# A change to a kernel

A Trainium2 kernel in raw Bass. Each change is traced through the code before it is run; then its result is given, and at the end why.

## The inputs

From the reference program:

~~~python
D_MODEL = 1024
BATCH = 1
SEQ = 512
DEPTH = 1
MEM_LEN = 256
HG_HEADS = 4
HG_KEY_DIM = 128
HG_VAL_DIM = 128
HG_KW = HG_HEADS * HG_KEY_DIM
HG_VW = HG_HEADS * HG_VAL_DIM
HG_CHUNK = 64
ATT_Q_HEADS = 8
ATT_KV_HEADS = 2
ATT_GROUP = ATT_Q_HEADS // ATT_KV_HEADS
ATT_HEAD_DIM = 64
ATT_QW = ATT_Q_HEADS * ATT_HEAD_DIM
ATT_KVW = ATT_KV_HEADS * ATT_HEAD_DIM
WINDOW = 128
ATT_BLOCK = 128
ROPE_THETA = 500000.0
ROT_DIM = ATT_HEAD_DIM // 4
MEM_HEADS = 4
MEM_HEAD_DIM = D_MODEL // MEM_HEADS
D_FF = 2816
CONV_WIDTH = 3
NORM_EPS = 1e-6
IN_SPLITS = (HG_KW, HG_KW, HG_KW, HG_VW, HG_VW, ATT_QW, ATT_KVW, ATT_KVW, D_MODEL, D_MODEL)
IN_COLS = sum(IN_SPLITS)
SPLIT_IDX = [int(c) for c in np.cumsum(IN_SPLITS)[:-1]]
CHUNK = 64
Q_BLOCK = 128
EPS = 1e-6
MLA_HEADS = 8
MLA_NOPE = 64
MLA_ROPE = 32
MLA_V = 64
MLA_Q_RANK = 384
MLA_KV_RANK = 256
ROPE_BASE = 10000.0
MLA_WIDTH = MLA_HEADS * MLA_V
DSA_HEADS = 8
DSA_HEAD_DIM = 64
DSA_WIDTH = DSA_HEADS * DSA_HEAD_DIM
def setup_inputs(seed=0):
    out = dict(first_inputs(seed))
    for name, value in second_inputs(seed + 1).items():
        if name != "x":
            out[name + "_2"] = value
    return out
def setup_inputs(seed=0):
    import zlib
    import numpy as np
    out = dict(_drawn_inputs(seed))
    spreads = {}
    factors = {'norm_mix': 4.625,
     'lower_bounds': 3.299,
     'hg_norm': 6.87,
     'attn_sink': 8.0,
     'norm_mem': 8.0,
     'norm_mem_kv': 8.0,
     'norm_ffn': 3.68,
     'conv_b': 8.0,
     'final_norm': 2.766,
     'norm_g_2': 4.432,
     'g_q_lat_2': 8.0,
     'g_kv_lat_2': 8.0}
    for name, (base, spread) in spreads.items():
        noise = np.random.default_rng([zlib.crc32(name.encode()), seed]).standard_normal(out[name].shape)
        drawn = base * np.exp(spread * noise) if base else spread * noise
        out[name] = __import__('jax').numpy.asarray(drawn.astype(out[name].dtype))
    for name, factor in factors.items():
        out[name] = (out[name] * factor).astype(out[name].dtype)
    return out
~~~

## The kernel

This version passes the check below. Parts that the changes do not touch are left out, as marked.

~~~python
from contextlib import ExitStack
import numpy as np
import concourse.bass as bass
from concourse import mybir
F32, F32R, I32 = mybir.dt.float32, mybir.dt.float32r, mybir.dt.int32
ACT = mybir.ActivationFunctionType
ALU = mybir.AluOpType
AX = mybir.AxisListType
P = 128
S = 512
ST = S // P
D = 1024
# ... lines 13 to 18 left out
HG_HEADS = 4
HG_SCALE = 128 ** -0.5
LEVELS = 7
HALF = P // 2
LQ = LEVELS * HALF
UNITS = ST + 1
# ... lines 25 to 85 left out
TURNED, _ = running([(f"head{h}", 1) for h in range(HG_HEADS)] + [("v_a", 1)] + [(f"mem{h}", 2) for h in range(MEM_HEADS)]
# ... lines 87 to 93 left out
KINDS = {
    "window": dict(heads=[0, 4, 1, 5, 2, 6, 3, 7], keys=band, per_round=8, banks=1, out="att"),
    "memory": dict(heads=list(range(MEM_HEADS)), keys=lambda i: (0, 2), per_round=4, banks=2, out="mem_out"),
    "mla": dict(heads=list(range(8)), keys=causal, per_round=8, banks=1, out="y_a"),
    "dsa": dict(heads=list(range(8)), keys=causal, per_round=8, banks=1, out="y_b"),
# ... lines 99 to 113 left out
CONST_R = [("Qf", LQ), ("Qb", LQ), ("Kf", LQ), ("Kb", LQ), ("Pf", P), ("Uf", P), ("Pb", P), ("Ub", P), ("all", P)]
# ... lines 115 to 119 left out
def build(nc, stream, xT, memT, pos, vecs, ident_d, const_r, const_a, const_d, sink_d, relb_d, gvec, outT):
    with ExitStack() as ctx:
# ... lines 122 to 155 left out
        qT = place("qT", [P, HG_HEADS, S])
        kk = place("kk", [P, 2, HG_HEADS, S])
# ... lines 158 to 287 left out
        f_made, lf_made, lf_turned, lh_made, lft_made, zero_one = (
            sem(n) for n in ("f_made", "lf_made", "lf_turned", "lh_made", "lft_made", "zero_one"))
        dec_done, exp_done, x_made, k_made = (sem(n) for n in ("dec_done", "exp_done", "x_made", "k_made"))
        kiz_made, kpz_made = sem("kiz_made"), sem("kpz_made")
        sc_done, masked, s_made = sem("sc_done"), sem("masked"), sem("s_made")
        cross_done, cross_out, o_done, o_out = (sem(n) for n in ("cross_done", "cross_out", "o_done", "o_out"))
# ... lines 294 to 333 left out
        def _(pe):
# ... lines 335 to 346 left out
                r = n_slot[0] % SPL
                n_slot[0] += 1
                pe.wait_ge(split_done, n_slot[0])
                return r
            def open_bank(g):
                if g >= 2:
                    out_of_bank(pe, g - 2)
                return bank(g % 2)
            def three(out, a, b, first, last):
                mm(out, a[0], b[0], start=first, stop=False)
                mm(out, a[0], b[1], start=False, stop=False)
                return mm(out, a[1], b[0], start=False, stop=last)
            def weight(r, j):
                return wH[:, r, P * j:P * j + P], wL[:, r, P * j:P * j + P]
            def parts(h, l, n):
                return [(h[:, k, :], l[:, k, :]) for k in range(n)]
            def project(stage, c0, n, xs, width=S, inputs=None):
                for c in range(c0, c0 + n):
                    out = open_bank(FIRST[stage] + c)[:, :width]
                    for k, x in enumerate(xs):
                        if k % BLK == 0:
                            r = open_slot()
                        if inputs is not None and c == c0:
                            pe.wait_ge(nl_made, SPLIT[inputs] + k + 1)
                        last = three(out, weight(r, k % BLK), x, k == 0, k == len(xs) - 1)
                        if k % BLK == BLK - 1 or k == len(xs) - 1:
                            last.then_inc(multiplied, 1)
            def turn_chunk(stage, raw, at, k, tiles=ST):
                out_of_bank(pe, FIRST[stage] + raw)
                out = open_bank(FIRST[stage] + at)
                for t in range(tiles):
                    cs = slice(P * t, P * t + P)
                    last = nc.tensor.transpose(out[:, cs], vraw[:, k % 2, cs], ident[:, :])
                last.then_inc(v_turned, 1)
            def values(stage, j):
                if j in RAW_AT:
                    project(stage, j, 1, n_parts)
                else:
                    c = TURN_AT.index(j)
                    turn_chunk(stage, RAW_AT[c], j, TURNED[stage] + c)
            def halves(stage, first, n_slots, k_n, xs, then=None):
                for s in range(n_slots):
                    g = FIRST[stage] + first(s)
                    r = open_slot()
                    for half in range(2):
                        out = open_bank(g + half)
                        for k in range(k_n):
                            last = three(out, weight(r, k_n * half + k), xs[k], k == 0, k == k_n - 1)
                    last.then_inc(multiplied, 1)
                    if then is not None:
                        then(s)
            def rotate(name, n, src, raw, perm):
                m = ROTATE[name] + n
                out_of_bank(pe, raw)
                if m >= 2:
                    pe.wait_ge(rot_used, m - 1)
                mm(bank(2 + m % 2), perm, src, start=True, stop=True).then_inc(rot_done, 1)
            def head_step(h, j):
                if j < 4:
                    project(f"head{h}", j, 1, n_parts, inputs="mix" if h + j == 0 else None)
                else:
                    turn_chunk(f"head{h}", 3, 4, TURNED[f"head{h}"])
            def recurrence(beside):
                def sums_of(out, d, i, m, first=True, last=True):
                    mm(out, lftH[:, d, i, :], m, start=first, stop=False)
                    return mm(out, lftL[:, d, i, :], m, start=False, stop=last)
                def turn_logs(h):
                    pe.wait_ge(lf_made, h + 1)
                    if h:
                        pe.wait_ge(exp_done, UNITS * h)
                    for d in range(2):
                        for i in range(ST):
                            cs = slice(P * i, P * i + P)
                            last = nc.tensor.transpose(bank(2 + d)[:, cs], lf[:, d, cs], ident[:, :])
# ... lines 421 to 428 stand in the diff
                        sums_of(bank(2)[:, cs], d, i, c_r("Pb" if d else "Pf"))
                        sums_of(bank(3)[:, cs], 1 - d, i, c_r("Uf" if d else "Ub"))
                        d = 0 if i >= 2 else 1
                        far = {3: 2, 0: 1}.get(i)
                        for b, dd, name in ((4, d, "Pb" if d else "Pf"), (5, 1 - d, "Uf" if d else "Ub")):
                            last = sums_of(bank(b)[:, cs], dd, i, c_r(name), last=far is None)
                            if far is not None:
                                last = sums_of(bank(b)[:, cs], dd, far, c_r("all"), first=False)
                    last.then_inc(dec_done, 1)
                def tile_decays(h, i):
                    if i == 1:
                        pe.wait_ge(cross_out, h + 1)
                    else:
                        pe.wait_ge(exp_done, UNITS * h + 1 + i)
                    for b, (d, name) in enumerate([(0, "Qf"), (1, "Qb"), (0, "Kf"), (1, "Kb")]):
                        last = sums_of(bank(2 + b)[:, :LQ], d, i, c_r(name, 0, LQ))
                    last.then_inc(dec_done, 1)
                def tile_scores(h, i):
                    n = ST * h + i
                    pe.wait_ge(x_made, UNITS * h + 2 + i)
                    if n:
                        pe.wait_ge(masked, n)
                    for l in range(LEVELS):
                        cs = slice(P * l, P * l + P)
                        mm(pair[3][:, cs], X[:, n % 2, 1, cs], X[:, n % 2, 0, cs], start=True, stop=True)
                    cs = slice(P * i, P * i + P)
                    if i == 0:
                        pe.wait_ge(k_made, h + 1)
                    mm(pair[3][:, P * LEVELS:], kfb[:, cs], qT[:, h, cs], start=True, stop=True).then_inc(sc_done, 1)
# ... lines 458 to 464 stand in the diff
                        mm(out[:, ts], E[:, b, 1, cs], E[:, b, 0, ts], start=True, stop=True)
                        far = slice(2 * P, 4 * P) if j < 2 else slice(0, 2 * P)
                        last = mm(out[:, far], E[:, b, 3, cs], E[:, b, 2, far], start=True, stop=True)
                    last.then_inc(cross_done, 1)
# ... lines 469 to 498 stand in the diff
                    if h:
                        pe.wait_ge(o_std, h)
                    mm(bank(7), ones[:, :], sq[:, h % 2, :], start=True, stop=True).then_inc(o_sum, 1)
            def attention(name, terms, value, probs, turned, beside=lambda x: None):
                kind = KINDS[name]
                units, u0, n = kind["units"], kind["first"], len(kind["units"])
                per, banks, k0 = kind["per_round"], kind["banks"], SPLIT[kind["out"]]
                def scores(x):
                    (h, i), u = units[x], u0 + x
                    a, b = kind["keys"](i)
                    if x >= 2:
                        pe.wait_ge(a_max, u - 1)
                    pairs = terms(h, i, slice(P * a, P * b))
                    for t, (w, m) in enumerate(pairs):
                        last = mm(bank(2 + u % 2)[:, :P * (b - a)], w, m, start=t == 0, stop=t == len(pairs) - 1)
                    last.then_inc(a_sc, 1)
                def turn_probs(x):
                    (h, i), u = units[x], u0 + x
                    a, b = kind["keys"](i)
                    pe.wait_ge(a_prob, u + 1)
                    if x >= 2:
                        pe.wait_ge(a_pt, u - 1)
                    for t in range(b - a):
                        cs = slice(P * t, P * t + P)
                        last = nc.tensor.transpose(bank(4 + u % 2)[:, cs], probs[:, u % 4, cs], ident[:, :])
                    last.then_inc(a_turn, 1)
                def weigh(j):
                    h = kind["heads"][j]
                    rnd = ST * j // per
                    pe.wait_ge(a_pt, u0 + ST * (j + 1))
                    ahead = 2 if banks == 1 else 1
                    if ST * j % per == 0 and rnd >= ahead:
                        pe.wait_ge(nt_made, k0 + banks * (rnd - ahead + 1))
                    for bk in range(banks):
                        out = bank(6 + (rnd % 2 if banks == 1 else bk))
                        for n_t, (t, qs) in enumerate(kind["serves"]):
                            w, rows = value(h, t, bk)
                            last = mm(out[rows, qs], w, turned[:, j % 2, t, qs], start=n_t == 0,
                                      stop=n_t == len(kind["serves"]) - 1)
                    last.then_inc(a_pv, 1)
                for x in range(n + PV_LAG):
                    if x < n:
                        scores(x)
                        beside(x)
                    if 0 <= x - TURN_LAG < n:
                        turn_probs(x - TURN_LAG)
                    y = x - PV_LAG
                    if y >= 0 and units[y][1] == ST - 1:
                        weigh(y // ST)
            def mix_step(stage, k, branch):
                if k % 4 < 2:
                    project(stage, k, 1, n_parts)
                    return
                half = k % 4 - 2
                out = open_bank(FIRST[stage] + k)
                if half == 0:
                    open_slot()
                r = (n_slot[0] - 1) % SPL
                for i in range(4):
                    last = three(out, weight(r, 4 * half + i), branch[i], i == 0, i == 3)
                if half == 1:
                    last.then_inc(multiplied, 1)
            def head_rows(h):
                return slice(64 * (h % 2), 64 * (h % 2) + 64)
            n_parts = parts(nH, nL, DC)
            pe.wait_ge(ones_set, 2)
            norm_sum("mix")
            pe.wait_ge(ld_a, 48)
            for j in range(5):
                head_step(0, j)
            pe.wait_ge(zero_one, 1)
            def head_beside(h, j):
                if h + 1 < HG_HEADS:
                    head_step(h + 1, j)
# ... lines 573 to 584 left out
            def window_terms(h, i, keys):
                rows = slice(64 * (h // 4), 64 * (h // 4) + 64)
                return [(qa[rows, h % 4, P * i:P * i + P], ka[rows, keys])]
# ... lines 588 to 621 left out
            def mem_terms(h, i, keys):
# ... lines 623 to 671 left out
            def mla_terms(h, i, keys):
                qs = slice(P * i, P * i + P)
                return [(qn[head_rows(h), h // 2, qs], kn[head_rows(h), h // 2, keys]),
                        (qp[:, h // 4, qs], kpz[:, h % 4, keys])]
# ... lines 676 to 683 left out
            def dsa_terms(h, i, keys):
                return [(qb[head_rows(h), h // 2, P * i:P * i + P], kb[head_rows(h), h // 2, keys])]
# ... lines 686 to 693 left out
        def _(act):
# ... lines 695 to 713 left out
                    A(sq[:, a % 2, :width] if c else sums[:, :width], x[:, c, :], ACT.Square).then_inc(sq_made, 1)
            def deviation(name, width=S):
                i = NORMS.index(name)
                act.wait_ge(sum_done, i + 1)
                if i:
                    act.wait_ge(r_made, i)
                A(std[:, :width], bank(7)[:, :width], ACT.Sqrt, scale=1.0 / (P * CHUNKS[name]), bias=EPS).then_inc(std_made, 1)
            def norm(name, x, ready):
                squares(name, x, ready)
                deviation(name)
            def raw_out(stage, at, k, width=S):
                copy_out(stage, at, vraw[:, k % 2, :width], lambda b: b[:, :width])
            def turned_out(stage, at, k, dst, width=S, scale=1.0, few=P):
                act.wait_ge(v_turned, k + 1)
                copy_out(stage, at, dst, lambda b: b[:, :width].rearrange("p (t k) -> p t k", k=P)[:, :, :few], scale)
            def values_out(stage, dst):
                for j in range(8):
                    if j in RAW_AT:
                        raw_out(stage, j, TURNED[stage] + RAW_AT.index(j))
                    else:
                        c = TURN_AT.index(j)
                        turned_out(stage, j, TURNED[stage] + c, dst[:, :, P * c:P * c + P])
            def high(name, c, dst, width=S):
                k = SPLIT[name] + c
                act.wait_ge(nt_made, k + 1)
                A(dst, nt[:, k % 2, :width], ACT.Copy).then_inc(nh_made, 1)
            def highs(name, dst, chunks, width=S):
                for c in range(chunks):
                    high(name, c, dst[:, c, :], width)
            def sigmoids(stage, n):
                for c in range(n):
                    b, _ = product(stage, c)
                    y = SILU[stage] + c
                    if c >= 2:
                        out_of_bank(act, FIRST[stage] + c - 2)
                    A(sgb[:, y % 2, :], b, ACT.Sigmoid).then_inc(sg_made, 1)
            def head_out(h, j):
                stage = f"head{h}"
                if j < 2:
                    b, free = product(stage, j)
                    A(kk[:, j, h, :], b, ACT.Sigmoid).then_inc(free, 1)
                elif j == 2:
                    b, _ = product(stage, j)
                    if h:
                        out_of_bank(act, FIRST[f"head{h - 1}"] + 2)
                    A(sgb[:, h % 2, :], b, ACT.Sigmoid).then_inc(sg_made, 1)
                elif j == 3:
                    raw_out(stage, 3, TURNED[stage])
                else:
                    turned_out(stage, 4, TURNED[stage], vr[:, :, P * h:P * h + P])
            def recurrence(beside):
                two = [x[:, :].rearrange("p (b t) -> p b t", b=2) for x in pair]
                def logs(h):
                    act.wait_ge(f_made, h + 1)
                    A(lf[:, :, :], lf[:, :, :], ACT.Ln).then_inc(lf_made, 1)
                def logs_high(h):
                    act.wait_ge(lf_turned, h + 1)
                    A(lftH[:, :, :, :].rearrange("p d t k -> p (d t k)"), pair[1][:, :], ACT.Copy).then_inc(lh_made, 1)
                def decays(n, width):
                    act.wait_ge(dec_done, n + 1)
                    if n >= 2:
                        act.wait_ge(x_made, n - 1)
                        if (n - 2) % UNITS == 0:
                            act.wait_ge(cross_done, (n - 2) // UNITS + 1)
                    for b in range(2):
                        last = A(E[:, n % 2, 2 * b:2 * b + 2, :width], two[1 + b][:, :, :width], ACT.Exp)
                    last.then_inc(exp_done, 1)
                def cross_copies(h):
                    act.wait_ge(cross_done, h + 1)
                    if h:
                        act.wait_ge(o_done, h)
                    for j in range(ST):
                        for a, b in ((0, P * j), (P * j + P, S)):
                            if b > a:
                                last = A(Sg[:, j, a:b], bank(2 + j)[:, a:b], ACT.Copy)
# ... lines 789 to 810 stand in the diff
                    act.wait_ge(o_out, h + 1)
                    if h >= 2:
                        act.wait_ge(o_sum, h - 1)
                    A(sq[:, h % 2, :], qT[:, h, :], ACT.Square).then_inc(o_sq, 1)
                    act.wait_ge(o_sum, h + 1)
                    A(E[:, 0, h, :], bank(7), ACT.Sqrt, scale=1.0 / P, bias=EPS).then_inc(o_std, 1)
            def attention(name, probs, turned, dst, sink=False, beside=lambda x: None):
                kind = KINDS[name]
                units, u0, n = kind["units"], kind["first"], len(kind["units"])
                per, banks = kind["per_round"], kind["banks"]
                for x in range(n + OUT_LAG + 2):
                    if x < n:
                        (h, i), u = units[x], u0 + x
                        a, b = kind["keys"](i)
                        st = stat[:, u % 4, :]
                        act.wait_ge(a_neg, u + 1)
                        if sink:
                            A(st[:, 3:4], sinks[:, h:h + 1], ACT.Exp, bias=st[:, 1:2])
                        px = probs[:, u % 4, :P * (b - a)]
                        A(px, px, ACT.Exp, bias=st[:, 1:2], accum_out=st[:, 2:3]).then_inc(a_exp, 1)
                        beside(x)
                    y = x - TURN_LAG
                    if 0 <= y < n:
                        (h, i), u = units[y], u0 + y
                        a, b = kind["keys"](i)
                        act.wait_ge(a_turn, u + 1)
                        j = y // ST
                        if i == 0 and j >= 2:
                            act.wait_ge(a_pv, kind["first_head"] + j - 1)
                        A(turned[:, j % 2, a:b, P * i:P * i + P],
                          bank(4 + u % 2)[:, :P * (b - a)].rearrange("p (t q) -> p t q", q=P), ACT.Copy).then_inc(a_pt, 1)
                    y = x - OUT_LAG - 1
                    if 0 <= y < n and y % per == per - 1:
                        for bk in range(banks):
                            c = (y // per) * banks + bk
                            high(kind["out"], c, dst[:, c, :])
            def mix_out(stage, k, sg, before=None):
                if k % 4 < 2:
                    c = 2 * (k // 4) + k % 4
                    y = 4 * (c // 2) + 2 + c % 2
                    if c >= 4:
                        out_of_bank(act, FIRST[stage] + y - 8)
                    elif before is not None:
                        out_of_bank(act, FIRST[before] + y + 8)
                    bk, free = product(stage, k)
                    A(sg[:, c % 4, :], bk, ACT.Sigmoid).then_inc(free, 1)
            def merge(stage, sg, dst, name, before):
                for k in range(16):
                    mix_out(stage, k, sg, before)
                    if k % 4 == 1 and k >= 4:
                        for c in (k // 2 - 2, k // 2 - 1):
                            high(name, c, dst[:, c, :])
                for c in (DC - 2, DC - 1):
                    high(name, c, dst[:, c, :])
            def residual(stage):
                return lambda c: out_of_bank(act, FIRST[stage] + c)
            act.dma_start(vec[:, :], vecs).then_inc(ld_vec, 16)
            act.dma_start(posi[:, :], pos.partition_broadcast(P)).then_inc(ld_pos, 16)
            act.dma_start(ident[:, :], ident_d).then_inc(ld_a, 16)
            act.dma_start(landing[:, :], const_r).then_inc(ld_r, 16)
            act.dma_start(sinks[:, :], sink_d.partition_broadcast(P)).then_inc(ld_a, 16)
            act.dma_start(cA[:, :], const_a).then_inc(ld_a, 16)
            act.wait_ge(lb_diff, 1)
            A(lbs[:, 16:32], lbs[:, 16:32], ACT.Exp).then_inc(lb_exp, 1)
            norm("mix", hT, lambda c: act.wait_ge(ld_x, 16 * DC // 2) if c == 0 else None)
            highs("mix", nH, DC)
            for j in range(5):
                head_out(0, j)
            act.wait_ge(angle_s, 1)
            A(sinA[:, :], sinA[:, :], ACT.Sin).then_inc(tables, 1)
            act.wait_ge(angle_c, 1)
            A(cosA[:, :], cosA[:, :], ACT.Sin, bias=float(np.pi / 2)).then_inc(tables, 1)
            def head_beside(h, j):
                if h + 1 < HG_HEADS:
                    head_out(h + 1, j)
# ... lines 886 to 896 left out
            attention("window", wx, wPT, attH, sink=True,
                      beside=lambda x: mix_out("rec_mix", x // 2, sgA) if x % 2 == 0 else None)
# ... lines 899 to 928 left out
            attention("memory", mx, mPT, moH, beside=mem_beside)
# ... lines 930 to 1008 left out
            attention("dsa", dx, dPT, ybH, beside=bias_beside)
# ... lines 1010 to 1019 left out
        def _(dve):
# ... lines 1021 to 1095 left out
                a = vec[:, VEC["lower"]:VEC["lower"] + 16].rearrange("p (d l h) -> p d l h", d=2, l=2)
                m = lbs[:, 0:8].rearrange("p (d h) -> p d h", d=2)
                e = lbs[:, 16:32].rearrange("p (d l h) -> p d l h", d=2, l=2)
                own(V.tensor_tensor(m, a[:, :, 0, :], a[:, :, 1, :], ALU.max))
                own(V.tensor_tensor(e[:, :, 0, :], a[:, :, 0, :], m, ALU.subtract))
                V.tensor_tensor(e[:, :, 1, :], a[:, :, 1, :], m, ALU.subtract).then_inc(lb_diff, 1)
                dve.wait_ge(lb_exp, 1)
                own(V.tensor_tensor(m, e[:, :, 0, :], e[:, :, 1, :], ALU.add))
                own(V.reciprocal(m, m))
                own(V.tensor_tensor(lbs[:, 32:40].rearrange("p (d h) -> p d h", d=2), e[:, :, 0, :], m, ALU.mult))
                own(V.tensor_scalar(lbs[:, 40:48], lbs[:, 32:40], -1.0, 1.0, ALU.mult, ALU.add))
                own(V.tensor_scalar(lbs[:, 48:56], lbs[:, 32:40], 1.0, None, ALU.subtract))
            def lb(which, d, h):
                i = 32 + 8 * which + 4 * d + h
                return lbs[:, i:i + 1]
            def recurrence():
                def forget(h):
                    for d in range(2):
                        out_of_bank(dve, FIRST[f"head{h}"] + d)
                        own(V.tensor_scalar(lf[:, d, :], kk[:, d, h, :], lb(1, d, h), lb(0, d, h), ALU.mult, ALU.add))
                    V.tensor_scalar(lf[:, :, :], lf[:, :, :], LN_FLOOR, None, ALU.max).then_inc(f_made, 1)
                def keys(h):
                    for d in range(2):
                        own(V.tensor_scalar(kk[:, d, h, :], kk[:, d, h, :], lb(2, d, h), lb(1, d, h), ALU.mult, ALU.add))
                    if h:
                        dve.wait_ge(sc_done, ST * h)
                    V.tensor_tensor(kfb[:, :], kk[:, 0, h, :], kk[:, 1, h, :], ALU.add).then_inc(k_made, 1)
                def cross(h):
                    n = UNITS * h
                    dve.wait_ge(exp_done, n + 1)
                    e = E[:, n % 2, :, :]
                    V.tensor_tensor(e[:, 0, :], e[:, 0, :], qT[:, h, :], ALU.mult)
                    V.tensor_tensor(e[:, 2, :], e[:, 2, :], qT[:, h, :], ALU.mult)
                    for b, view in ((1, "p (a two k) -> p two a k"), (3, "p (two a k) -> p two a k")):
                        for d in range(2):
                            x = e[:, b, :].rearrange(view, two=2, k=P)[:, d]
                            last = V.tensor_tensor(x, x, kk[:, d, h, :].rearrange(view, two=2, k=P)[:, d], ALU.mult)
                    last.then_inc(x_made, 1)
                def tile(h, i):
                    n, m = UNITS * h + 1 + i, ST * h + i
                    dve.wait_ge(exp_done, n + 1)
                    if m >= 2:
                        dve.wait_ge(sc_done, m - 1)
                    cs = slice(P * i, P * i + P)
                    for l in range(LEVELS):
                        c = 1 << l
                        def two(x):
                            return x.rearrange("p (b two c) -> p two b c", two=2, c=c)
                        ls, xs = slice(HALF * l, HALF * l + HALF), slice(P * l, P * l + P)
                        for kind, half, b, src in ((0, 1, 0, qT[:, h, cs]), (0, 0, 1, qT[:, h, cs]),
                                                   (1, 0, 2, kk[:, 0, h, cs]), (1, 1, 3, kk[:, 1, h, cs])):
                            last = V.tensor_tensor(two(X[:, m % 2, kind, xs])[:, half],
                                                   E[:, n % 2, b, ls].rearrange("p (b c) -> p b c", c=c),
                                                   two(src)[:, half], ALU.mult)
                    last.then_inc(x_made, 1)
                def select(h, i):
                    m = ST * h + i
                    dve.wait_ge(sc_done, m + 1)
                    if m:
                        dve.wait_ge(s_made, m)
                    V.tensor_tensor(lev[:, :, :], pair[3][:, :].rearrange("p (l t) -> p l t", l=8),
                                    c_a("level", 0, 8 * P).rearrange("p (l t) -> p l t", l=8),
                                    ALU.mult).then_inc(masked, 1)
                    dve.wait_ge(masked, m + 1)
                    if h and i == 0:
                        dve.wait_ge(o_done, h)
                    V.tensor_reduce(Sg[:, i, P * i:P * i + P], lev[:, :, :].rearrange("p l t -> p t l"),
                                    AX.X, ALU.add).then_inc(s_made, 1)
                def logs_low(h):
                    dve.wait_ge(lh_made, h + 1)
                    V.tensor_tensor(lftL[:, :, :, :].rearrange("p d t k -> p (d t k)"), pair[1][:, :],
                                    lftH[:, :, :, :].rearrange("p d t k -> p (d t k)").bitcast(F32),
                                    ALU.subtract).then_inc(lft_made, 1)
                def queries(h):
                    dve.wait_ge(sg_made, SILU["q_r"] + h + 1)
# ... lines 1171 to 1199 stand in the diff
                    V.scalar_tensor_tensor(out=qT[:, h, :], in0=qT[:, h, :], scalar=vcol("hg_norm", h), in1=E[:, 0, h, :],
                                           op0=ALU.mult, op1=ALU.mult).then_inc(o_norm, 1)
            def rotary_angles():
                dve.wait_ge(ld_pos, 16)
                own(V.tensor_copy(ang[:, :], posi[:, :]))
                own(V.tensor_scalar(ang[:, :], ang[:, :], vcol("inv_freq", 0), None, ALU.mult))
                pi = float(np.float32(3.1415925))
                for out, shift, lo, hi, done in ((sinA, 0.0, -pi, pi, angle_s),
                                                 (cosA, 0.25, -1.5 * np.pi + 1e-6, 0.5 * np.pi - 1e-6, angle_c)):
                    own(V.tensor_scalar(turn[:, :], ang[:, :], 1.0 / TWO_PI, shift, ALU.mult, ALU.add))
                    own(V.tensor_scalar(turn[:, :], turn[:, :], ROUND, None, ALU.add))
                    own(V.tensor_scalar(turn[:, :], turn[:, :], ROUND, None, ALU.subtract))
                    src = ang
                    for part in (PI_A, PI_B, PI_C):
                        own(V.scalar_tensor_tensor(out=out[:, :], in0=turn[:, :], scalar=-part, in1=src[:, :],
                                                   op0=ALU.mult, op1=ALU.add))
                        src = out
                    V.tensor_scalar(out[:, :], out[:, :], lo, hi, ALU.max, ALU.min).then_inc(done, 1)
            def attention(name, x_buf, scale, mask, hi, lo, bias=None, sink=False, gate=None,
                          beside=lambda x: None):
                kind = KINDS[name]
                units, u0, n = kind["units"], kind["first"], len(kind["units"])
                per, banks = kind["per_round"], kind["banks"]
                def row_max(x):
                    (h, i), u = units[x], u0 + x
                    a, b = kind["keys"](i)
                    w, st = P * (b - a), stat[:, u % 4, :]
                    dve.wait_ge(a_sc, u + 1)
                    if x >= 4:
                        dve.wait_ge(a_turn, u - 3)
                    sx, src, by = x_buf[:, u % 4, :w], bank(2 + u % 2)[:, :w], scale
                    if bias is not None:
                        own(V.scalar_tensor_tensor(out=sx, in0=src, scalar=scale, in1=bias(h, i),
                                                   op0=ALU.mult, op1=ALU.add))
                        src, by = sx, 1.0
                    V.tensor_tensor_reduce(out=sx, in0=src, in1=mask(i), scale=by, scalar=LOWEST, op0=ALU.add,
                                           op1=ALU.max, accum_out=st[:, 0:1]).then_inc(a_max, 1)
                    dve.wait_ge(a_max, u + 1)
                    if sink:
                        V.tensor_scalar(st[:, 1:2], st[:, 0:1], sinks[:, h:h + 1], -1.0, ALU.max, ALU.mult).then_inc(a_neg, 1)
                    else:
                        V.tensor_scalar(st[:, 1:2], st[:, 0:1], -1.0, None, ALU.mult).then_inc(a_neg, 1)
                def normalise(x):
                    (h, i), u = units[x], u0 + x
                    a, b = kind["keys"](i)
                    px, st = x_buf[:, u % 4, :P * (b - a)], stat[:, u % 4, :]
                    dve.wait_ge(a_exp, u + 1)
                    total = st[:, 2:3]
                    if sink:
                        own(V.tensor_tensor(st[:, 4:5], st[:, 2:3], st[:, 3:4], ALU.add))
                        total = st[:, 4:5]
                    own(V.reciprocal(st[:, 5:6], total))
                    V.tensor_scalar(px, px, st[:, 5:6], None, ALU.mult).then_inc(a_prob, 1)
                for x in range(n + OUT_LAG + 3):
                    if x < n:
                        row_max(x)
                    if 0 <= x - NORM_LAG < n:
                        normalise(x - NORM_LAG)
                    if x < n:
                        beside(x)
                    y = x - OUT_LAG
                    if 0 <= y < n and y % per == per - 1:
                        rnd = y // per
                        for bk in range(banks):
                            c = rnd * banks + bk
                            out = open_split(kind["out"], c)
                            dve.wait_ge(a_pv, kind["first_head"] + y // ST + 1)
                            src = bank(6 + (rnd % 2 if banks == 1 else bk))
                            if gate is None:
                                V.tensor_copy(out, src).then_inc(nt_made, 1)
                            else:
                                V.tensor_tensor(out, src, gate[:, c, :], ALU.mult).then_inc(nt_made, 1)
                    y = x - OUT_LAG - 2
                    if 0 <= y < n and y % per == per - 1:
# ... lines 1274 to 1324 left out
            attention("window", wx, ATT_SCALE, band_mask, attH, attL, sink=True,
                      beside=lambda x: first_branch("rec_mix", x // 8, sgA, mtA) if x % 8 == 6 else None)
# ... lines 1327 to 1436 left out
def level_constants():
    out = {n: np.zeros((P, LQ), np.float32) for n in ("Qf", "Qb", "Kf", "Kb")}
# ... lines 1439 to 1499 left out
def weight_stream(a):
# ... lines 1501 to 1539 left out
    for h in range(HG_HEADS):
# ... lines 1541 to 1550 left out
def feature_vectors(a):
# ... lines 1552 to 1557 left out
    lower = a["lower_bounds"].reshape(2, 2, HG_HEADS, P).transpose(3, 0, 1, 2).reshape(P, 16)
# ... lines 1559 to 1586 left out
~~~

## The check

Each version is built for the chip and then run in the instruction-level simulator with its race detector on. The run must end, and the outputs must be finite and agree with the reference within bounds. A version can fail by a data race, a semaphore race, a deadlock, NaN or inf, wrong values, a read of memory that it has not written, or a refusal by the build. The simulator fills memory that was never written with NaN and refuses most reads of bytes that still belong to an earlier tile.

## Change 1, to the kernel above

~~~diff
--- before.py
+++ after.py
@@ -421,8 +421,6 @@
                     last.then_inc(lf_turned, 1)
                 def cross_decays(h):
                     pe.wait_ge(lft_made, h + 1)
-                    if h:
-                        pe.wait_ge(o_out, h)
                     for i in range(ST):
                         cs = slice(P * i, P * i + P)
                         d = 0 if i % 2 else 1
@@ -458,7 +456,10 @@
                 def cross_scores(h):
                     b = (UNITS * h) % 2
                     pe.wait_ge(x_made, UNITS * h + 1)
-                    pe.wait_ge(exp_done, UNITS * h + 2)
+                    if h:
+                        pe.wait_ge(o_out, h)
+                    else:
+                        pe.wait_ge(exp_done, 2)
                     for j in range(ST):
                         out, cs, t = bank(2 + j), slice(P * j, P * j + P), j ^ 1
                         ts = slice(P * t, P * t + P)
@@ -469,30 +470,34 @@
                 def output(h):
                     pe.wait_ge(cross_out, h + 1)
                     pe.wait_ge(s_made, ST * (h + 1))
-                    if h + 1 < HG_HEADS:
-                        pe.wait_ge(lft_made, h + 2)
+                    pe.wait_ge(exp_done, UNITS * (h + 1) + (2 if h + 1 < HG_HEADS else 0))
                     for j in range(ST):
                         last = mm(bank(2), vr[:, j, P * h:P * h + P], Sg[:, j, :], start=j == 0, stop=j == ST - 1)
                     last.then_inc(o_done, 1)
                 turn_logs(0)
+                cross_decays(0)
+                tile_decays(0, 0)
                 for h in range(HG_HEADS):
-                    cross_decays(h)
+                    more = h + 1 < HG_HEADS
                     beside(h, 0)
-                    tile_decays(h, 0)
-                    beside(h, 1)
-                    beside(h, 2)
                     cross_scores(h)
                     tile_scores(h, 0)
                     tile_decays(h, 1)
-                    beside(h, 3)
+                    beside(h, 1)
                     tile_decays(h, 2)
                     tile_scores(h, 1)
+                    beside(h, 2)
                     tile_decays(h, 3)
                     tile_scores(h, 2)
+                    if more:
+                        turn_logs(h + 1)
+                    beside(h, 3)
+                    tile_scores(h, 3)
+                    if more:
+                        cross_decays(h + 1)
                     beside(h, 4)
-                    if h + 1 < HG_HEADS:
-                        turn_logs(h + 1)
-                    tile_scores(h, 3)
+                    if more:
+                        tile_decays(h + 1, 0)
                     output(h)
                 for h in range(HG_HEADS):
                     pe.wait_ge(o_sq, h + 1)
@@ -789,22 +794,26 @@
                     last.then_inc(cross_out, 1)
                 logs(0)
                 logs_high(0)
+                decays(0, S)
+                decays(1, LQ)
                 for h in range(HG_HEADS):
-                    n = UNITS * h
-                    decays(n, S)
-                    decays(n + 1, LQ)
-                    for j in range(3):
-                        beside(h, j)
+                    n, more = UNITS * h, h + 1 < HG_HEADS
+                    beside(h, 0)
                     cross_copies(h)
                     decays(n + 2, LQ)
+                    beside(h, 1)
+                    decays(n + 3, LQ)
+                    decays(n + 4, LQ)
+                    if more:
+                        logs(h + 1)
+                        logs_high(h + 1)
+                    beside(h, 2)
                     beside(h, 3)
-                    decays(n + 3, LQ)
-                    if h + 1 < HG_HEADS:
-                        logs(h + 1)
-                    decays(n + 4, LQ)
+                    if more:
+                        decays(n + UNITS, S)
                     beside(h, 4)
-                    if h + 1 < HG_HEADS:
-                        logs_high(h + 1)
+                    if more:
+                        decays(n + UNITS + 1, LQ)
                     act.wait_ge(o_done, h + 1)
                     A(qT[:, h, :], bank(2), ACT.Copy).then_inc(o_out, 1)
                 for h in range(HG_HEADS):
@@ -1171,29 +1180,31 @@
                     b, free = product(f"head{h}", 2)
                     V.scalar_tensor_tensor(out=qT[:, h, :], in0=b, scalar=HG_SCALE, in1=sgb[:, h % 2, :],
                                            op0=ALU.mult, op1=ALU.mult).then_inc(free, 1)
-                forget(0)
-                queries(0)
-                keys(0)
-                logs_low(0)
-                for h in range(HG_HEADS):
+                def start(h):
+                    keys(h)
                     out_of_bank(dve, FIRST[f"head{h}"] + 2)
                     cross(h)
                     tile(h, 0)
+                forget(0)
+                logs_low(0)
+                queries(0)
+                start(0)
+                for h in range(HG_HEADS):
+                    more = h + 1 < HG_HEADS
                     tile(h, 1)
                     select(h, 0)
-                    if h + 1 < HG_HEADS:
-                        queries(h + 1)
                     tile(h, 2)
+                    if more:
+                        forget(h + 1)
                     select(h, 1)
-                    if h + 1 < HG_HEADS:
-                        forget(h + 1)
                     tile(h, 3)
                     select(h, 2)
-                    if h + 1 < HG_HEADS:
+                    if more:
                         logs_low(h + 1)
+                        queries(h + 1)
                     select(h, 3)
-                    if h + 1 < HG_HEADS:
-                        keys(h + 1)
+                    if more:
+                        start(h + 1)
                 for h in range(HG_HEADS):
                     dve.wait_ge(o_std, h + 1)
                     own(V.reciprocal(E[:, 0, h, :], E[:, 0, h, :]))
~~~

### Trace

1. Hunks in order.
- PE `cross_decays`: drops `pe.wait_ge(o_out, h)` (bank 2).
- PE `cross_scores`: for h>0, `exp_done, UNITS * h + 2` becomes `o_out, h`; h=0 keeps `exp_done, 2`.
- PE `output`: `lft_made, h + 2` becomes `exp_done, UNITS * (h + 1) + 2` (20 at h=3). The loop is rotated: `cross_decays(h + 1)` and `tile_decays(h + 1, 0)` now precede `output(h)` (banks 2 to 5).
- ACT: the exponentials of units n+5 and n+6 move ahead of the head-h copy-out; `beside` calls, `logs` and `logs_high` move (E, lf, lftH).
- DVE: `start` groups `keys`, `cross` and `tile(h, 0)`; `forget`, `queries` and `logs_low` move (lf, kk, kfb, qT, lftL, X, E).

2. Does bank 2 lose its guard without the wait in `cross_decays`? In PE order for head h, `cross_decays(h+1)` comes before `output(h)`, so the last output in bank 2 is that of h-1. `cross_scores(h)` is already past `o_out, h`, which is ACT's copy of output h-1. Nothing unread is overwritten. For h=0 no output exists.

3. Does `cross_scores(1)` overwrite banks 2 to 5 while ACT still reads unit 6? PE passed `output(0)` first, which waits `exp_done` 5+2 = 7, meaning units 0 to 6 are done. `output(1)` waits 12 and `output(2)` 17, the values the old wait asked for. The removed wait is inherited from PE's own queue, in which a later instruction is issued after an earlier one's wait.

4. Does `output(h)` write bank 2 over live data? After `turn_logs(h+1)` in banks 2 and 3, `cross_decays(h+1)` waits `lft_made, h+2`; DVE increments that after reading `pair[1]`, itself after `lh_made` from ACT's read. So both readers are done. `tile_decays(h+1,0)` waits `exp_done` 5(h+1)+1, and `output(h)` waits one more. At h=3 the wait is 20, all four heads' five units. The old `lft_made` wait is thus kept, inside `cross_decays`.

5. `turn_logs(h+1)` writes banks 2 and 3 after `tile_decays(h,3)`. For h=0 its wait is `exp_done, UNITS * 1` = 5, exactly unit 4, the last tile. Banks 4 and 5 of `cross_decays(1)` are freed by the same value.

6. Are lftH and lftL overwritten while PE still reads them? The last head-h readers are the matmuls of `tile_decays(h,3)`. `logs_high` waits `lf_turned, h+2`, raised by a transpose behind them on PE. The Trainium skill's TensorEngine page states that matmuls start and complete in program order, and that a transpose is a matmul with transpose mode on. `logs_low` follows through `lh_made`. Closed.

7. lf: `forget(h+1)` stands after `tile(h,2)`, which waited `exp_done` 5h+4. That needs dec_done from PE after `turn_logs(h)`, so the old lf has been read. ACT's Ln waits `f_made`, PE's transpose `lf_made`.

8. E slots. `decays(n+5)` reuses the slot of unit n+3: `pe`-free, read only by DVE, and `act.wait_ge(x_made, n - 1)` with argument n+5 gives n+4, i.e. unit n+3 done. `decays(n+6)` gets x_made n+5. For h=0 these are x_made 4 and 5. Unit 7 lands in the slot of cross unit 5: (7-2)%5 = 0, so it waits `cross_done` 2, and x_made 6. For the middle trip h=1, unit 11 waits x_made 10; at h=2, unit 16 waits 15. No reader is left out.

9. Could the ACT exponentials deadlock, since unit n+5 precedes `o_out`? Trip h=0:
- PE: `tile_decays(0,3)`, then `tile_scores(0,2)` needing x_made 4 and masked 2.
- DVE: `tile(0,2)` (exp_done 4), `forget(1)`, `select(0,1)` (sc_done 2). `forget(1)` needs chunks 0 and 1 of head 1 freed by ACT's `beside(0,0)` and `beside(0,1)`, both ahead of `decays(3)`. So masked 2 comes.
- ACT: `decays(4)` gives exp_done 5, `logs(1)`; PE turns, ACT `logs_high(1)`.
- DVE: `tile(0,3)`, `select(0,2)`, then `logs_low(1)`; PE `tile_scores(0,3)` needs masked 3, which precedes `logs_low`.
- PE `cross_decays(1)` gives dec_done 6; ACT, after `beside` 2 and 3, runs `decays(5)`.
The chain advances.

10. Does `queries(h+1)`, moved late, stall PE's `beside(h,4)`? That turn opens chunk 4's bank and needs chunk 2 out, freed by `queries`. DVE reaches it after `logs_low(h+1)`, waiting on sg_made from ACT's `beside(h,2)`, which waits on PE's `beside(h,2)`, earlier. Neither needs `beside(h,4)`. Chunk 3 needs chunk 1 out, by ACT's `beside(h,1)`. The raw copy is ACT's `beside(h,3)`, before `decays(n+5)`, and PE's `beside(h,3)` precedes `tile_scores(h,3)`. No cycle.

11. End of trip: PE `tile_decays(1,0)` after exp_done 6; ACT `beside(0,4)`, then `decays(6)` (dec_done 7, x_made 5 from `tile(0,3)`); PE `output(0)` needs exp_done 7 and s_made 4. `select(0,3)` stands before `start(1)`, so s_made does not depend on `start(1)`. ACT then copies out, o_out 1, and `cross_scores(1)` follows x_made 6 from `start(1)`. ACT's next `beside(1,0)` is met by PE before that.

12. DVE buffers: `keys(h+1)` rewrites kfb after `sc_done, ST * h` = 4(h+1). `tile(h+1,0)` rewrites X[0] after sc_done 4h+3, covering tile 4h+2. `cross` reads qT after the `out_of_bank` wait kept inside `start`; kk passes through `own`. Head 0's `queries` before `keys` is unchanged. For h=3 no head-4 call is made under `more`.

13. Sg: `cross_copies(h)` waits `o_done, h`; the diagonal waits it in `select(h,0)`; `output` waits both producers. After the loop, E[:,0,h,:] is rewritten behind o_done 4, hence s_made 16, beyond `tile(3,2)`. Is qT[:,h] overwritten too soon by the output copy? o_done follows s_made, hence all scores of h.

14. The bodies of `product`, `out_of_bank` and the `head_beside` tails are left out; per engine, the order of `beside` calls 0 to 4 is the old one, so weight slots are consumed alike.

15. Weighing: no hazard or cycle was found. The riskiest access is `cross_scores(h)` writing banks 2 to 5 without its own exponential wait; `pe.wait_ge(exp_done, UNITS * (h + 1) + (2 if h + 1 < HG_HEADS else 0))` closes it, and `o_out, h` closes bank 2. The forecast is a pass, with residual doubt in the unprinted helpers.

Verdict before the run: it passes the check (chance of passing: 88 in 100).

### Result

The version deadlocked.

~~~text
DeadlockException: Deadlock detected!
simulate(): machine quiescent with 16 timeline(s) still parked — deadlock:
  Core 0: PE waits for ACT, ACT waits for PE.
  The program has branches, so an instruction said to be still to come may never run.
  Core 0: PE is stuck at I-411 (Matmult, kernel.py:379): freed0 (Sem107) is 1 and must be >= 2. ACT I-7950 (Activation, kernel.py:712) would add 1, but comes 1 instruction after I-7949, where ACT is stuck; 126 more instructions would add to it.
  Core 0: ACT is stuck at I-7949 (EventSemaphore, just before kernel.py:712): v_turned (Sem137) is 0 and must be >= 1. PE I-414 (Matmult, kernel.py:379) would add 1, but comes 3 instructions after I-411, where PE is stuck; 21 more instr
~~~

## Trying a fix

PE stands in `turn_chunk`, whose transpose of head 0's chunk 4 needs `freed0` 2; ACT, likely in `head_out(0, 4)`, needs that turn's first `v_turned`. The printed adder, ACT I-7950, is likely chunk 4's own later copy. With bank 0 likely holding chunks 0, 2 and 4, the missing second release is chunk 2's, given by DVE's `queries(0)`. The change moved `logs_low(0)` ahead of it. That waits `lh_made` 1 from ACT's `logs_high(0)`, which stands after `head_out(0, 4)`. The cycle is PE, DVE, ACT, PE; DVE is unnamed and the message is cut. The repair must release chunk 2 before DVE waits on `lh_made`, so `queries(0)` goes first, as before the change. In the loop `logs_high(h + 1)` precedes `beside(h, 4)`, so `queries(h + 1)` can stay.

~~~diff
--- before.py
+++ after.py
@@ -1187,6 +1187,6 @@
                     tile(h, 0)
                 forget(0)
+                queries(0)
                 logs_low(0)
-                queries(0)
                 start(0)
                 for h in range(HG_HEADS):
~~~

`queries(0)` needs only chunk 2's product and `sg_made`, both ahead of chunk 4's turn on their engines, so the cycle opens. No count changes, and `start(0)` still follows both calls. Tracing the first trip and entry to the second finds every producer before its waiter, with `exp_done` 7 before `output(0)` and `o_out` 1 before `cross_scores(1)`. A hidden fault could lie in the left-out `head_beside` tails, which run differently against the rotated loop at head 3. Chance of passing: 88 in 100.

The patched version passed the check.

The run confirms that `queries(0)` ahead of `logs_low(0)` ends the deadlock and that no second fault stops this check; the patched version was not run on a chip. The patch cures the fault and adds no wait. It gives up only head 0's early `logs_low`; the rotated loop stays. No other printed place needs mending. What the try says of `head_beside` and of ACT I-7950 was a guess at left-out lines.

## Why change 1 failed

The rule comes from the code: `open_bank(g)` does `out_of_bank(pe, g - 2)`, so a chunk cannot open until the chunk two before it is read out. Before the change, `queries(0)` stood ahead of `logs_low(0)` on DVE, so that release never queued behind a wait on the logs.

A chip would hang too (not run): the code's waits form a cycle, and the Trainium skill's page on debugging hangs lists unsatisfiable semaphore waits as a cause.

The trace in hindsight. Step 10 asked the right question, "Does `queries(h+1)`, moved late, stall PE's `beside(h,4)`?", and named the right dependency, but only for heads 1 to 3. For head 0 the order is reversed: `for j in range(5): head_step(0, j)` and ACT's matching loop stand before `turn_logs(0)` and `logs_high(0)`. No step ran that prologue.

Step 12 came closest: "Head 0's `queries` before `keys` is unchanged." That is true, but the order against `logs_low(0)` had changed: the diff removes `queries(0)`, `keys(0)`, `logs_low(0)` and adds `logs_low(0)` before `queries(0)`. Step 9 likewise began its trace after the prologue, so "The chain advances" took its first state for granted. Step 15 is false in its weighing: it took the access of `cross_scores(h)` to banks 2 to 5 for the riskiest place and forecast a pass, while the cycle stood in head 0's prologue. The patched version keeps the loop that steps 9 to 11 traced and passes. The recounted waits of steps 2 to 8 hold.

To carry over. When a software-pipelined loop is rotated, trace the prologue on every engine as its own trip: a call that frees a bank must not be queued behind a wait whose producer stands after the work needing that bank.
